# A change to a kernel

A Trainium2 kernel in Tile. Each change is traced through the code before it is run; then its result is given, and at the end why.

## The inputs

From the reference program:

~~~python
D_MODEL = 2048
BATCH = 1
SEQ = 512
DEPTH = 2
CTX_LEN = 256
GRID_W = 64
EPS = 1e-6
NEG = -1e30
N_MOD = 3
A_HEADS = 4
A_DK = 128
A_DV = 128
A_WIDTH = A_HEADS * A_DV
B_HEADS = 4
B_DH = 128
B_WIDTH = B_HEADS * B_DH
C_Q_HEADS = 8
C_KV_HEADS = 2
C_DH = 128
C_WIDTH = C_Q_HEADS * C_DH
MIX_WIDTH = A_WIDTH + B_WIDTH + C_WIDTH
CHUNK = 64
CONV_WIDTH = 3
ATTN_BLOCK = 128
WINDOW = 128
ROPE_BASE = 10000.0
ROPE_AXIS_DIM = C_DH // 2
PROJ_LAYOUT = (
    ('a_q', A_HEADS * A_DK), ('a_f_fwd', A_HEADS * A_DK), ('a_f_bwd', A_HEADS * A_DK),
    ('a_i', A_WIDTH), ('a_gate', A_WIDTH),
    ('b_q', B_WIDTH), ('b_k', B_WIDTH), ('b_v', B_WIDTH), ('b_o', B_WIDTH),
    ('b_gates', 4 * B_HEADS), ('b_z', B_WIDTH),
    ('c_q', C_WIDTH), ('c_k', C_KV_HEADS * C_DH), ('c_v', C_KV_HEADS * C_DH), ('c_z', C_WIDTH),
)
PROJ_WIDTH = 3 * A_HEADS * A_DK + 2 * A_WIDTH + 5 * B_WIDTH + 4 * B_HEADS + 2 * C_WIDTH + 2 * C_KV_HEADS * C_DH
_drawn_inputs = setup_inputs
def setup_inputs(seed: int = 0) -> dict:
    key = jax.random.key(seed)
    ks = jax.random.split(key, 16)
    nrm = jax.random.normal
    x = nrm(ks[0], (BATCH, SEQ, D_MODEL), jnp.float32)
    c = nrm(ks[1], (BATCH, D_MODEL), jnp.float32)
    ctx = nrm(ks[2], (BATCH, CTX_LEN, D_MODEL), jnp.float32)
    c_ctx = nrm(ks[3], (D_MODEL,), jnp.float32)
    w_mod = nrm(ks[4], (DEPTH, D_MODEL, N_MOD * D_MODEL), jnp.float32) * D_MODEL ** -0.5
    b_mod = 0.02 * nrm(ks[5], (DEPTH, N_MOD * D_MODEL), jnp.float32)
    g_pre = 1.0 + 0.05 * nrm(ks[6], (DEPTH, D_MODEL), jnp.float32)
    g_post = 1.0 + 0.05 * nrm(ks[7], (DEPTH, D_MODEL), jnp.float32)
    w_in = nrm(ks[8], (DEPTH, D_MODEL, PROJ_WIDTH), jnp.float32) * D_MODEL ** -0.5
    hgrn_lb_logits = nrm(ks[9], (DEPTH, 2 * A_HEADS * A_DK), jnp.float32)
    mlstm_conv_w = nrm(ks[10], (DEPTH, CONV_WIDTH, 2 * B_WIDTH), jnp.float32) * CONV_WIDTH ** -0.5
    i_bias = 0.1 * nrm(ks[11], (DEPTH, 2, 1, B_HEADS), jnp.float32)
    f_bias = 3.0 + 3.0 * jax.random.uniform(ks[12], (DEPTH, 2, 1, B_HEADS), jnp.float32)
    mlstm_gate_bias = jnp.concatenate([i_bias, f_bias], axis=2).reshape(DEPTH, 4 * B_HEADS)
    attn_sink = nrm(ks[13], (DEPTH, C_Q_HEADS), jnp.float32)
    w_out = nrm(ks[14], (DEPTH, MIX_WIDTH, D_MODEL), jnp.float32) * MIX_WIDTH ** -0.5
    return {'x': x, 'c': c, 'ctx': ctx, 'c_ctx': c_ctx, 'w_mod': w_mod, 'b_mod': b_mod,
            'g_pre': g_pre, 'g_post': g_post, 'w_in': w_in, 'hgrn_lb_logits': hgrn_lb_logits,
            'mlstm_conv_w': mlstm_conv_w, 'mlstm_gate_bias': mlstm_gate_bias,
            'attn_sink': attn_sink, 'w_out': w_out}
def setup_inputs(seed=0):
    import zlib
    import numpy as np
    out = dict(_drawn_inputs(seed))
    spreads = {}
    factors = {'hgrn_lb_logits': 4.815, 'attn_sink': 8.0}
    for name, (base, spread) in spreads.items():
        noise = np.random.default_rng([zlib.crc32(name.encode()), seed]).standard_normal(out[name].shape)
        drawn = base * np.exp(spread * noise) if base else spread * noise
        out[name] = jnp.asarray(drawn.astype(out[name].dtype))
    for name, factor in factors.items():
        out[name] = (out[name] * factor).astype(out[name].dtype)
    return out
~~~

## The kernel

This version passes the check below. Parts that the changes do not touch are left out, as marked.

~~~python
from contextlib import ExitStack, nullcontext
import numpy as np
import concourse.bass as bass
import concourse.tile as tile
from concourse import mybir
F32 = mybir.dt.float32
F32R = mybir.dt.float32r
I32 = mybir.dt.int32
AF = mybir.ActivationFunctionType
ALU = mybir.AluOpType
AX = mybir.AxisListType
P = 128
D = 2048
KT = 16
NL = 512
NC = 256
NT = NL + NC
XW = NL + 2 + NC
CO = NL + 2
DEPTH = 2
EPS = 1e-6
NEG = -1e30
SCALE = float(128.0 ** -0.5)
COLP = [0, 128, 256, 384, CO, CO + 128]
COLN = [0, 128, 256, 384, 512, 640]
FWD = [4, 5, 0, 1, 2, 3]
BWD = [5, 4, 3, 2, 1, 0]
def tile_names():
    names = []
    names.append("bg")
    for h in range(4):
        names += [f"aq{h}", f"af{h}", f"ab{h}", f"ai{h}", f"ag{h}"]
    for h in range(4):
        names += [f"bq{h}", f"bk{h}", f"bv{h}", f"bo{h}", f"bz{h}"]
    names += ["ck0", "ck1", "cv0", "cv1"]
    for h in range(4):
        names += [f"cq{h}", f"cz{h}"]
    names += [f"cq{h}" for h in range(4, 8)] + [f"cz{h}" for h in range(4, 8)]
    return names
NAMES = tile_names()
TIDX = {n: i for i, n in enumerate(NAMES)}
LAST_CTX = {"bg"} | {f"{p}{h}" for p in ("af", "ab", "ai", "bk", "bv") for h in range(4)} | {
    "ck0", "ck1", "cv0", "cv1"}
def emit(tc, I, out, cfg=None, dbg=None):
# ... lines 45 to 49 left out
    V, S, G, T = nc.vector, nc.scalar, nc.gpsimd, nc.tensor
    const = ctx.enter_context(tc.tile_pool(name="const", bufs=1))
    xp = ctx.enter_context(tc.tile_pool(name="xp", bufs=1))
    wp = ctx.enter_context(tc.tile_pool(name="wp", bufs=4))
    psP = ctx.enter_context(tc.tile_pool(name="psP", bufs=2, space=bass.MemoryType.PSUM))
    psW = ctx.enter_context(tc.tile_pool(name="psW", bufs=1, space=bass.MemoryType.PSUM))
    psS = ctx.enter_context(tc.tile_pool(name="psS", bufs=2, space=bass.MemoryType.PSUM))
    def sps(n, name):
        return psS.tile([P, 512], F32, tag="s", name=name)[:, 0:n]
    def dump(name, ap):
        if dbg is not None and name in dbg:
            nc.sync.dma_start(dbg[name], ap)
    def cload(name, shape):
        t = const.tile(shape, F32, name="c_" + name)
        nc.sync.dma_start(t, I[name])
        return t
    cc = cload("cc", [P, KT, 2])
    one = const.tile([P, 1], F32, name="one")
    V.memset(one, 1.0)
    rb = const.tile([P, XW], F32, name="rb")
# ... lines 70 to 74 left out
    C_ = {}
    def early_consts():
        for name, shape in (("sel", [P, 2]), ("bmod", [P, DEPTH, 48]), ("gpre", [P, DEPTH, KT]),
                            ("sel8", [P, 8])):
            C_[name] = cload(name, shape)
    def late_consts():
        for name, shape in (("gpost", [P, DEPTH, KT]), ("ident", [P, P]), ("lbl", [P, DEPTH, 8]),
                            ("convw", [P, DEPTH, 8, 3]), ("gbias", [P, DEPTH]), ("sink", [P, DEPTH, 8]),
                            ("amask", [P, 7, 64]), ("cmask", [P, 2, P])):
            C_[name] = cload(name, shape)
        C_["nsink"] = const.tile([P, DEPTH, 8], F32, name="nsink")
        V.tensor_scalar(out=C_["nsink"], in0=C_["sink"], scalar1=-1.0, scalar2=None, op0=ALU.mult)
    lbt = const.tile([P, 2, 8], F32, name="lbt")
    lb_mx = const.tile([P, 8], F32, name="lb_mx")
    lb_e = const.tile([P, 2, 8], F32, name="lb_e")
# ... lines 90 to 102 left out
    def rsqrt_cols(pool, ss, n, mult, tag):
        r = pool.tile([P, 8], F32, tag=tag + "r", name=tag + "r")[:, 0:n]
        y = pool.tile([P, 8], F32, tag=tag + "y", name=tag + "y")[:, 0:n]
        t = pool.tile([P, 8], F32, tag=tag + "t", name=tag + "t")[:, 0:n]
        V.tensor_scalar(out=r, in0=ss, scalar1=mult, scalar2=EPS, op0=ALU.mult, op1=ALU.add)
        h = pool.tile([P, 8], F32, tag=tag + "h", name=tag + "h")[:, 0:n]
# ... lines 109 to 118 left out
    def token_rstd(pool, acc, n, dst, d0s, tag, later=False):
        ps = sps(n, "ssps")
        for j in range(n):
            T.matmul(ps[:, j:j + 1], acc[:, j * P:j * P + P], one, start=True, stop=True)
        ss = pool.tile([P, 8], F32, tag=tag + "s", name=tag + "s")
        V.tensor_copy(ss[:, 0:n], ps)
        y = rsqrt_cols(pool, ss[:, 0:n], n, 1.0 / D, tag)
        def spread():
            for d0, js in zip(d0s, (range(0, min(n, 4)), range(4, n))):
                if not len(js):
                    continue
                w = sps(len(js) * P, "rbps")
                for i, j in enumerate(js):
                    T.matmul(w[:, i * P:i * P + P], y[:, j:j + 1].to_broadcast([P, P]), C_["ident"],
                             start=True, stop=True)
                V.tensor_copy(dst[:, d0:d0 + len(js) * P], w)
# ... lines 135 to 137 left out
    def stage(src, n=512, pri=False):
        t = wp.tile([P, 512], F32, tag="st", name="st", bufs=7)
        nc.sync.dma_start(t[:, 0:n], src)
        return t
    modt = [const.tile([P, 48, 2], F32, name=f"modt{l}") for l in range(DEPTH)]
    gs = [const.tile([P, KT, 2], F32, name=f"gs{l}") for l in range(DEPTH)]
    gg = [const.tile([P, KT, 2], F32, name=f"gg{l}") for l in range(DEPTH)]
    shh = [const.tile([P, KT, 2], F32R, name=f"shh{l}") for l in range(DEPTH)]
    shl = [const.tile([P, KT, 2], F32R, name=f"shl{l}") for l in range(DEPTH)]
    sc2 = const.tile([P, KT, 2], F32, name="sc2")
    scs = const.tile([P, 512], F32, name="scs")
    mo = const.tile([P, 512], F32, name="mo")
    def emit_mod(l, n, slots=(), between=None):
        ps = sps(512, "modps")
        for kt in range(KT):
            if kt == 8 and between is not None:
                between()
            if kt < len(slots):
# ... lines 156 to 168 left out
    def emit_mods(l, third, g, slots=(), side=True):
        if side or g == 0:
            mods_ps[:] = [sps(512, "modps")]
        ps = mods_ps[0]
        for i in range(2):
            kt = 2 * g + i
            ws = []
            for j in range(4):
# ... lines 177 to 180 left out
                else:
                    ws.append(stage(src))
            prev = None
            for j in (3, 2, 1, 0) if side else range(4):
                with tc.issue_after(prev) if side and prev is not None else nullcontext():
                    prev = T.matmul(ps[32 * j:32 * j + 32, :], scs[:, 32 * kt:32 * kt + 32], ws[j],
                                    start=(i == 0 and (side or g == 0)), stop=(i == 1 and (side or g == 7)),
                                    tile_position=(0, 32 * j)).ins
        if not side and g < 7:
            return
        if g == 0 or not side:
            V.tensor_copy(mo, ps)
        else:
# ... lines 194 to 234 left out
    XP = (NL + 2, NC + 2)
    xs = [[None] * KT, [None] * KT]
    def new_x(kt):
        for o in range(2):
            xs[o][kt] = [xp.tile([P, XP[o]], F32R, tag=f"x{o}{c}{kt}", name=f"x{o}{c}{kt}") for c in "hl"]
    prio = [True]
    def urgent():
        return tc.high_priority() if prio[0] else nullcontext()
    def load_w(src, pool=None, bufs=4):
        with urgent():
            raw = wp.tile([P, 4, P], F32, tag="raw", name="raw", bufs=4)
            nc.sync.dma_start(raw, src)
            hi = (pool or wp).tile([P, 4, P], F32R, tag="hi", name="hi", bufs=bufs)
            lo = (pool or wp).tile([P, 4, P], F32R, tag="lo", name="lo", bufs=bufs)
            S.copy(out=hi, in_=raw)
            V.tensor_tensor(out=lo, in0=raw, in1=hi.bitcast(F32), op=ALU.subtract)
        return hi, lo
    class Proj:
        def __init__(self, src, segs, wide=False, outs=None):
            self.src, self.segs, self.outs, self.lead = src, segs, outs, False
            if outs is not None:
                self.ps = None
            elif wide:
                self.ps = psW.tile([P, 1024], F32, tag="w", name="pp")
            else:
                self.ps = psP.tile([P, 1024], F32, tag="p", name="pp")
        def load(self, q):
            self.w = load_w(self.src[q])
        def mm(self, kt, first, last_):
            for i, (w, j) in enumerate(((0, 0), (0, 1), (1, 0))):
                for k, (o, x0, n, p0) in enumerate(self.segs):
                    dst = self.ps[:, p0:p0 + n] if self.outs is None else self.outs[k][0]
                    T.matmul(dst, self.w[w][:, kt % 4, :], xs[o][kt][j][:, x0:x0 + n],
                             start=(first and i == 0 and (self.outs is None or self.outs[k][1])),
                             stop=(last_ and i == 2 and (self.outs is None or self.outs[k][2])))
    def run_proj(projs, before=None, order=(0, 1, 2, 3), then=None, by_kt=True):
        for q in order:
            if before is not None:
                before(q)
            for p in projs:
                p.load(q)
            if then is not None:
                then(q)
            kts = range(4 * q, 4 * q + 4)
            for kt, p in [(kt, p) for kt in kts for p in projs] if by_kt else [(kt, p) for p in projs for kt in kts]:
                p.mm(kt, kt == 4 * order[0], kt == 4 * order[3] + 3)
    SEG_C = ((1, 0, NC + 2, NL),)
    SEG_L = ((0, 0, NL, 0),)
    SEG_ALL = SEG_L + SEG_C
    SEG_EARLY = SEG_L + ((1, 2, NC, CO),)
    SEG_LAT = ((0, 0, 256, 256), (0, 256, 258, 512))
    PACE = ({"c": 0.7, "a": 0.2, "b": 1.2}, {"c": 0.3, "a": 0, "b": 0.5})
    LAST = (2, 3, 0, 1)
    DIRECT = 7
    def split_part(o, kt, d0, n, src, scale=None):
        h, lo = (x[:, d0:d0 + n] for x in xs[o][kt])
        if scale is None:
            a = S.copy(out=h, in_=src)
            v = V.tensor_tensor(out=lo, in0=src, in1=h.bitcast(F32), op=ALU.subtract)
        else:
            a = S.activation(out=h, in_=src, func=AF.Copy, scale=scale)
            v = V.scalar_tensor_tensor(out=lo, in0=src, scalar=scale, in1=h.bitcast(F32),
                                       op0=ALU.mult, op1=ALU.subtract)
        return a.ins, v.ins
    def put_shift(l, kt, o):
        d0 = (NL, 0)[o]
        for x, sh in zip(xs[o][kt], (shh, shl)):
            V.tensor_copy(x[:, d0:d0 + 2], sh[l][:, kt, :].bitcast(F32))
    EARLY = ["ck0", "cv0", "cq0", "cz0", "cq1", "cz1"]
    def emit_start(U, E_, Z, PAIR, small, make_early):
# ... lines 305 to 308 left out
        sg = const.tile([P, KT, 2], F32, name="sgc")
# ... lines 310 to 314 left out
        def third(i, j):
            if j == 0:
                two[i] = PAIR(i, "mw").rearrange("p a b -> p (a b)")
            return two[i][:, 512 * j:512 * j + 512]
        def spare(q):
            x0 = [lambda t=f"x0{c}{k}": xp.tile([P, XP[0]], F32, tag=t, name="mw")[:, 0:512]
                  for k in range(4 + 4 * q, KT) for c in "hl"]
            one_ = [lambda: U(10, "mw")[:, 0:512]] + [lambda: Z("mw")[:, 0:512] for _ in range(2)]
            pairs = [lambda i=i, j=j: third(i, j) for i in range(3) for j in range(3)]
            return (one_ + pairs, x0, x0 + one_, pairs)[q]
        parts = list(range(8))
        lv = []
        def half(j):
            if j == 0:
                lv.append(small("lvc", 1280, 1))
            return lv[0][:, 512 * j:512 * j + 512]
        more = [lambda i=i, j=j: third(i, j) for i in range(3) for j in range(3)] + [
            lambda j=j: half(j) for j in range(2)]
        def shift_part(q):
            if parts:
                g = parts.pop(0)
                emit_mods(0, 0, g, more[8 * g:8 * g + 8], side=False)
        def part(q):
            emit_mod(0, 4 + q, slots=spare(q), between=early_consts if q == 0 else None)
            if q == 2:
                late_consts()
        def inputs(q):
            for kt in range(4 * q, 4 * q + 4):
                new_x(kt)
                x = U((5, 7, 8)[kt % 4], "xs") if kt % 4 < 3 else small("lvc", 1280, 1)
                nc.sync.dma_start(x[:, 0:NT], I["xin"][kt])
                for o, (s0, d0, n) in enumerate(((0, 0, NL), (NL, 2, NC))):
# ... lines 347 to 358 left out
        pa, pb = (psP.tile([P, 1024], F32, tag="p", name="pp") for _ in range(2))
        pw = psW.tile([P, 1024], F32, tag="w", name="pp")
# ... lines 361 to 364 left out
        ps = [Proj(I["win"][0, TIDX[nm]], SEG_EARLY, outs=o) for nm, o in zip(EARLY, outs)]
        prio[0] = False
        part(0)
        run_proj(ps, then=inputs)
        early_dst = make_early()
        for i, nm in enumerate(EARLY):
            if i < 4:
                src = [o[0] for o in outs[i]]
            else:
                p = Proj(I["win"][0, TIDX[nm]], SEG_EARLY)
                run_proj([p], shift_part)
                src = [p.ps[:, 0:NL], p.ps[:, CO:XW]]
            with tc.high_priority():
                for c0, x in zip((0, CO), src):
                    n = x.shape[1]
                    V.tensor_tensor(out=early_dst[nm][:, c0:c0 + n], in0=x, in1=rb[:, c0:c0 + n], op=ALU.mult)
        prio[0] = True
        for kt in range(KT):
            put_shift(0, kt, 1)
        V.tensor_copy(shs[:, 0:512].rearrange("p (k w) -> p k w", w=32)[:, :, 0:2], modt[0][:, 0:KT, :])
        for names in (EARLY[0:4], EARLY[4:]):
            n = len(names)
            w = psW.tile([P, 1024], F32, tag="w", name="shps")
            ps = [w[:, 0:P], w[:, 512:512 + P]] + [sps(P, "shps") for _ in range(n - 2)]
            so = wp.tile([P, 512], F32, tag="st", name="so", bufs=7)
# ... lines 390 to 403 left out
    def run_units(l, last, up, mods):
# ... lines 405 to 408 left out
        def U(i, name):
            return up.tile([P, 776], F32, tag=f"u{i}", name=name)
        def PAIR(i, name):
            return up.tile([P, 2, 776], F32, tag=f"p{i}", name=name)
        def Z(name):
            return up.tile([P, 776], F32, tag="z", name=name, bufs=2)
        def E_(name):
            return up.tile([P, 776], F32, tag="e", name=name, bufs=2)
        def small(tag, n, bufs=2):
            return up.tile([P, n], F32, tag=tag, name=tag, bufs=bufs)
        def is_lat(nm):
            return last and nm not in LAST_CTX
        def proj(nm):
            if nm in early:
# ... lines 423 to 425 left out
            p = Proj(I["win"][l, TIDX[nm]], SEG_LAT if is_lat(nm) else SEG_ALL)
            if l == 0 and gate:
                emit_mods(0, 2, gate.pop(0))
            pace = PACE[l].get(nm[0], 0) if nm != "bg" else 0
            def mod_step(q):
                calls[0] += 0 if gate else pace
                while calls[0] >= 1 and mods and not gate:
                    calls[0] -= 1
                    add_mod(*mods.pop(0))
            run_proj([p], mod_step, order=LAST if nm == "bz3" else (0, 1, 2, 3))
            return p
        def evac(nm, p, dst, extra=None, bias=True):
            with tc.high_priority():
                return evac_(nm, p, dst, extra, bias)
        def biases(nm, z):
            return [(slice(c0, c0 + n), z[:, NL + j:NL + j + 1])
                    for j, (c0, n) in enumerate(((0, NL), (CO, NC))) if j == 0 or not is_lat(nm)]
        def evac_(nm, p, dst, extra, bias):
            if nm in early:
# ... lines 445 to 452 left out
            for cs, b in biases(nm, dst) if bias else ():
                if extra is None:
                    V.tensor_scalar(out=dst[:, cs], in0=dst[:, cs], scalar1=b, scalar2=None, op0=ALU.add)
                else:
# ... lines 457 to 459 left out
        def silu_bias(nm, z):
            e = E_("sg")
            for cs, b in biases(nm, z):
                S.activation(out=e[:, cs], in_=z[:, cs], func=AF.Sigmoid, bias=b)
                V.scalar_tensor_tensor(out=z[:, cs], in0=z[:, cs], scalar=b, in1=e[:, cs],
                                       op0=ALU.add, op1=ALU.mult)
        def width(nm):
            return NL if is_lat(nm) else XW
        def silu_inplace(z, w, mul=None):
            e = E_("sg")
            S.activation(out=e[:, 0:w], in_=z[:, 0:w], func=AF.Sigmoid)
            if mul is None:
                V.tensor_tensor(out=z[:, 0:w], in0=z[:, 0:w], in1=e[:, 0:w], op=ALU.mult)
            else:
                V.scalar_tensor_tensor(out=z[:, 0:w], in0=z[:, 0:w], scalar=mul, in1=e[:, 0:w],
                                       op0=ALU.mult, op1=ALU.mult)
        def to_tokens(src, dst, chunks, width_=P):
            two = isinstance(dst, list) and len(dst) == 2
            dst = dst if isinstance(dst, list) else [dst]
            for i, g in enumerate((chunks[0:4], chunks[4:6])):
                if not g:
                    continue
                t, c0 = (dst[i], g[0]) if two else (dst[0], 0)
                d = t[:, 0:(g[-1] + 1 - c0) * width_].rearrange("p (c w) -> p c w", w=width_)
                ps = sps(len(g) * P, "tps")
                for j, c in enumerate(g):
                    T.transpose(ps[:, j * P:j * P + P], src[:, COLP[c]:COLP[c] + P], C_["ident"])
                S.copy(out=d[:, g[0] - c0:g[0] - c0 + len(g), 0:P], in_=ps.rearrange("p (c w) -> p c w", w=P))
        ALLC = [0, 1, 2, 3, 4, 5]
        OUTC = [0, 1, 2, 3] if last else ALLC
        nout = len(OUTC)
        def to_mixed(tok, gate, kt):
            w = psW.tile([P, 1024], F32, tag="w", name="mixps")
# ... lines 493 to 495 left out
            V.tensor_tensor(out=m[:, 0:NL], in0=w[:, 0:NL], in1=gate[:, 0:NL], op=ALU.mult)
            if not last:
                V.tensor_tensor(out=m[:, NL:NT], in0=w[:, NL:NT], in1=gate[:, CO:XW], op=ALU.mult)
            n = nout * P
            if kt == DIRECT:
                for o, d0, s0, n_ in ((1, 2, NL, NC), (0, 0, 0, NL)):
                    if o == 0 or not last:
                        tail[:] = split_part(o, kt, d0, n_, m[:, s0:s0 + n_])
            if kt != DIRECT or dbg is not None:
                nc.sync.dma_start(mixd[l][kt][:, 0:n], m[:, 0:n])
        def token_norm(tok):
            ss = small("ss", 8)
            for c in OUTC:
                j_ = small("sqj", P, 1)
                S.activation(out=j_, in_=tok[:, c * P:c * P + P], func=AF.Square,
                             accum_out=ss[:, c:c + 1])
            rs = rsqrt_cols(up, ss[:, 0:nout], nout, 1.0 / 128.0, "tn")
            t3 = tok[:, 0:nout * P].rearrange("p (c w) -> p c w", w=P)
            V.tensor_tensor(out=t3, in0=t3, in1=rs.unsqueeze(2).to_broadcast([P, nout, P]), op=ALU.mult)
        gT = up.tile([P, 2, 6, 4, 4], F32, name="gT")
        crb = up.tile([P, 48], F32, name="crb")
        def b_gates():
            p = proj("bg")
            z = evac("bg", p, Z("zg"), extra=C_["gbias"][:, l:l + 1])
            L = E_("Lg")
# ... lines 521 to 524 left out
            F_, M_ = U(8, "Fg"), U(9, "Mg")
# ... lines 526 to 529 left out
                    def rd(t, a):
                        x = t[a:a + 32, s0:s0 + n]
                        return x[:, ::-1] if rev else x
# ... lines 533 to 549 left out
            A_, B_ = U(11, "Ag"), Z("Bg")
            WI, WS = E_("WI"), E_("WS")
# ... lines 552 to 555 left out
            NB = U(5, "NB")
            PK = [U(7, "PF"), U(8, "PB")]
            for d, (r0, rev) in enumerate(((0, False), (64, True))):
                for s0, d0, n in ((0, NL, NC), (NC, 0, NL)):
                    def rd(t):
                        x = t[r0:r0 + 32, s0:s0 + n]
                        return x[:, ::-1] if rev else x
# ... lines 563 to 578 left out
        def mixed(t, c0, n, b, two=776):
            ap = [tuple(t.ap[0]), (2 * b, n // (2 * b)), (b + two, 2), (1, b)]
            ap = ap[0:1] + [x for x in ap[1:] if x[1] > 1]
            return bass.AP(tensor=t.tensor, offset=t.offset + c0, ap=ap)
        def blocks(t, c0, b, o0, o1, one_=False):
            ap = [tuple(t.ap[0]), (2 * b, 128 // b), (o1 - o0, 2), (0 if one_ else 1, b)]
            return bass.AP(tensor=t.tensor, offset=t.offset + c0 + o0, ap=ap)
        def unit_a(h):
# ... lines 587 to 607 left out
            AT = U(7, "AT")
# ... lines 609 to 613 left out
            for gi, (c0, chunks) in enumerate(((CO, (4, 5)), (0, (0, 1)), (256, (2, 3)))):
                sc = chunks[0] in OUTC
                g = slice(c0, c0 + 256)
                if sc:
# ... lines 618 to 620 left out
                    lv = psW.tile([P, 1024], F32, tag="w", name="lv")
                    scores = []
                    def score(prev, slot, km, qm, swap=0):
                        for i in range(2):
                            for c in range(2):
                                o = i * 512 + slot * 64
                                t0, t1 = i * P + 64 * c, i * P + 64 * (c ^ swap)
                                with tc.issue_after(prev) if prev is not None else nullcontext():
                                    prev = T.matmul(lv[64 * c:64 * c + 64, o:o + 64], km[:, t0:t0 + 64],
                                                    qm[:, t1:t1 + 64], start=True, stop=True,
                                                    tile_position=(0, 64 * c)).ins
                        return prev
                    score(None, 6, km, qm)
                    V.tensor_tensor(out=Q2[:, ::-1, g], in0=q[:, g].unsqueeze(1).to_broadcast([P, 2, 256]),
# ... lines 635 to 651 left out
                if sc:
                    prev = None
                    for x in scores[::-1]:
                        prev = score(prev, *x)
                    for i, c in enumerate(chunks):
                        tm = small("tm", 448, 1)
# ... lines 658 to 696 left out
            w = psW.tile([P, 1024], F32, tag="w", name="aops")
            prev = None
            for c in OUTC:
                ps, cs = w[:, c * P:c * P + P], slice(COLP[c], COLP[c] + P)
                prods = [(Q_[:, cs], St[d][order[d].index(c)]) for d, Q_ in enumerate((Qf, Qb))]
                prods = [x for x in prods if x[1] is not None] + [(AT[:, c * P:c * P + P], vt[:, c * P:c * P + P])]
                with tc.issue_after(prev) if prev is not None else nullcontext():
                    for i, (a_, b_) in enumerate(prods):
                        prev = T.matmul(ps, a_, b_, start=(i == 0), stop=(i == len(prods) - 1)).ins
            for c0 in (0, 512):
                if c0 < nout * P:
# ... lines 708 to 711 left out
        def conv(z, dst, nm, i):
            segs = ((0, NL),) if is_lat(nm) else ((0, NL), (CO, NC))
            w = width(nm)
            V.tensor_scalar(out=dst[:, 0:w], in0=z[:, 0:w], scalar1=C_["convw"][:, l, i, 1:2], scalar2=None,
                            op0=ALU.mult)
            for s, n in segs:
                V.scalar_tensor_tensor(out=dst[:, s + 1:s + n], in0=z[:, s:s + n - 1],
                                       scalar=C_["convw"][:, l, i, 0:1], in1=dst[:, s + 1:s + n],
                                       op0=ALU.mult, op1=ALU.add)
                V.scalar_tensor_tensor(out=dst[:, s:s + n - 1], in0=z[:, s + 1:s + n],
                                       scalar=C_["convw"][:, l, i, 2:3], in1=dst[:, s:s + n - 1],
                                       op0=ALU.mult, op1=ALU.add)
        def unit_b(h):
            bb = []
            QK = PAIR(0, "bqk")
            KB = PAIR(1, "bkb")
# ... lines 728 to 737 left out
            WT = [U(8, "WTf"), U(9, "WTb")]
            w = psW.tile([P, 1024], F32, tag="w", name="stps")
# ... lines 740 to 753 left out
            KW = bb
# ... lines 755 to 758 left out
            VO = PAIR(2, "bvo")
# ... lines 760 to 820 left out
            for g in (OUTC[0:4], OUTC[4:6]):
                if not g:
                    continue
                n = len(g) * P
# ... lines 825 to 834 left out
        def rope(z, cosT, sinT):
            t = E_("rope")
            V.tensor_tensor(out=t[0:64, 0:NL], in0=z[64:P, 0:NL], in1=sinT[64:P], op=ALU.mult)
            V.tensor_tensor(out=t[64:P, 0:NL], in0=z[0:64, 0:NL], in1=sinT[0:64], op=ALU.mult)
            V.tensor_tensor(out=z[:, 0:NL], in0=z[:, 0:NL], in1=cosT, op=ALU.mult)
            V.tensor_tensor(out=z[:, 0:NL], in0=z[:, 0:NL], in1=t[:, 0:NL], op=ALU.add)
        def halves(z, i, name, w):
            t = up.tile([P, 2, 776], F32R, tag=f"p{i}", name=name)
            S.copy(out=t[:, 0, 0:w], in_=z[:, 0:w])
            V.tensor_tensor(out=t[:, 1, 0:w], in0=z[:, 0:w], in1=t[:, 0, 0:w].bitcast(F32), op=ALU.subtract)
            return t
        def every(t, c0, step, n, w=P):
            return bass.AP(tensor=t.tensor, offset=t.offset + c0, ap=[tuple(t.ap[0]), (step, n), (1, w)])
        def attend(h, cs, q, kr, vt, m):
            n_ = len(cs)
            ps = psW.tile([P, 1024], F32, tag="w", name="scps")
# ... lines 851 to 865 left out
            mx, bi, su, si = (sm[:, 2 * i:2 * i + n_] for i in range(4))
            if n_ == 2 and ns[0] == ns[1]:
                V.tensor_reduce(out=mx, in_=ps.rearrange("p (c k) -> p c k", c=2), axis=AX.X, op=ALU.max)
            else:
# ... lines 870 to 900 left out
        def unit_c():
            CS = PAIR(1, "cs")
# ... lines 903 to 905 left out
            def values(g):
                nm = f"cv{g}"
                z = evac(nm, proj(nm), None if nm in early else U(5, "zcv"))
                if g == 0 or not last:
                    ts = [small("lvc", 1280, 1)[:, 0:NT]]
                else:
                    ts = [wp.tile([P, 512], F32, tag="st", name="cvt", bufs=7)[:, 0:n] for n in (NL, NC)]
                to_tokens(z, ts, ALLC)
                return [t[:, c:c + P] for t in ts for c in range(0, t.shape[1], P)]
            vts = []
            for h in range(8):
                g = h // 4
                if h % 4 == 0:
                    nm = f"ck{g}"
                    z = evac(nm, proj(nm), None if nm in early else U(7, "zck"))
                    rope(z, cosT, sinT)
                    kr = halves(z, 0, "ckr", XW)
                    vt = vts.pop(0) if vts else values(g)
                    if f"cv1" in ready:
                        vts.append(values(1))
                nm, zn = f"cq{h}", f"cz{h}"
                q = evac(nm, proj(nm), None if nm in early else U((7, 5)[h % 2], "cq"))
                rope(q, cosT, sinT)
                q = halves(q, 2, "cqr", width(nm))
                m = evac(zn, proj(zn), None if zn in early else U(10 + h % 2, "cz"), bias=False)
                silu_bias(zn, m)
                for cs in ((0, 3), (1,), (2,)) if last else ((0, 3), (1, 4), (2, 5)):
                    attend(h, cs, q, kr, vt, m)
                nc.sync.dma_start(mixd[l][8 + h][:, 0:NL], m[:, 0:NL])
                if not last:
                    nc.sync.dma_start(mixd[l][8 + h][:, NL:NT], m[:, CO:XW])
        if l == 0:
            def make_early():
                early.update({"ck0": Z("zck"), "cv0": Z("zcv"), "cq0": U(7, "cq"), "cz0": U(10, "cz"),
                              "cq1": U(5, "cq"), "cz1": U(11, "cz")})
                return early
            emit_start(U, E_, Z, PAIR, small, make_early)
            emit_lb()
        unit_c()
        b_gates()
        for h in range(4):
            unit_a(h)
        for h in range(4):
            unit_b(h)
        while gate:
            emit_mods(0, 2, gate.pop(0))
        while mods:
            add_mod(*mods.pop(0))
    ready = {}
    tail = []
    def project_mid(l, pp):
        passes = ((1, 2, NL, NC, 1), (0, 0, 0, 256, 0), (0, 256, 256, 256, 0))
        order = LAST
        def load_pass(i):
            o, d0, s0, n, v = passes[i]
            for q in order:
                for kt in range(4 * q, 4 * q + 4):
                    if kt != DIRECT:
                        split_part(o, kt, d0, n, stage(mixd[l][kt][:, s0:s0 + n], n)[:, 0:n])
        load_pass(0)
        with tc.issue_after(tail[0]), tc.issue_after(tail[1]):
            for i in range(1, len(passes)):
                load_pass(i)
        def sums(n, tag):
            acc = pp.tile([P, n], F32, tag=tag, name=tag, bufs=2 + (tag == "accn"))
            def add(src, first):
                if first:
                    S.activation(out=acc, in_=src, func=AF.Square)
                else:
                    sq = pp.tile([P, n], F32, tag="sq" + tag, name="sq", bufs=2)
                    S.activation(out=sq, in_=src, func=AF.Square)
                    return V.tensor_tensor(out=acc, in0=acc, in1=sq, op=ALU.add)
            return acc, add
        def project(i, hook=None):
            o, d0, s0, n, v = passes[i]
            acc, add = sums(n, "acc")
            ys = []
            for g in ([[0, 1, 2, 3]] if i == 0 else []) + [[j] for j in range(4 * (i == 0), KT)]:
                seg = ((o, d0, n, 0),)
                if len(g) > 1:
                    ps = [psP.tile([P, 1024], F32, tag="p", name="pp") for _ in range(2)]
                    pr = [Proj(I["wout"][l, j], seg, outs=((ps[j // 2][:, 512 * (j % 2):512 * (j % 2) + n],
                                                            True, True),)) for j in g]
                else:
                    pr = [Proj(I["wout"][l, j], seg, wide=(i == 0 and g[0] == 4)) for j in g]
                run_proj(pr, order=order, by_kt=False)
                for j, p in zip(g, pr):
                    res = p.ps[:, 0:n] if p.outs is None else p.outs[0][0]
                    y = pp.tile([P, n], F32, tag=f"y{i % 2}_{j}", name=f"y{i % 2}_{j}")
                    with tc.high_priority():
                        S.activation(out=y, in_=res, func=AF.Copy, scale=gg[l][:, j, v:v + 1])
                        done = add(res, j == 0)
                    ys.append(y)
                if hook is not None:
                    with tc.issue_after(done.ins) if done is not None else nullcontext():
                        hook(g[-1])
            return ys, acc
        def norm(i, acc):
            n = passes[i][3]
            rby = pp.tile([P, n], F32, tag="rby", name="rby", bufs=2)
            return rby, token_rstd(const, acc, n // P, rby, (0, 0), "rs", True)
        def residual(i, kt, y, rby, add=None):
            o, d0, s0, n, v = passes[i]
            V.tensor_tensor(out=y, in0=y, in1=rby, op=ALU.mult)
            xr = pp.tile([P, n], F32, tag="xr", name="xr", bufs=12)
            nc.sync.dma_start(xr, I["xin"][kt][:, s0:s0 + n])
            V.tensor_tensor(out=y, in0=y, in1=xr, op=ALU.add)
            split_part(o, kt, d0, n, y, gs[l + 1][:, kt, v:v + 1])
            if i != 1:
                put_shift(l + 1, kt, o)
            add(y, kt == 0)
            if v == 0:
                nc.sync.dma_start(x1d[kt][:, s0:s0 + n], y)
        nxt = [None] * len(passes)
        def finish(i, ys, acc):
            nxt[i], add = sums(256, "accn")
            st = {}
            def step(j):
                if "kt" not in st:
                    st["rby"], st["spread"] = norm(i, acc)
                    st["kt"] = 0
                else:
                    if st["kt"] == 0:
                        st["spread"]()
                    for _ in range(2 if j < KT - 1 else KT):
                        if st["kt"] < KT:
                            residual(i, st["kt"], ys[st["kt"]], st["rby"], add)
                            st["kt"] += 1
            return step
        hook = None
        for i in range(len(passes)):
            hook = finish(i, *project(i, hook))
        for i in range(2):
            token_rstd(const, nxt[i], 2, rb, ((CO, 0)[i], 0), "rs")
        hook(0)
        seg = [(o, d0, n, p0) for (o, d0, s0, n, v), p0 in zip(passes, (NL, 0, 256))]
        seg[0] = (1, 0, NC + 2, NL)
        lead = [(nm, Proj(I["win"][l + 1, TIDX[nm]], seg[0:2], wide=(i == 2)))
                for i, nm in enumerate(("ck0", "cv0", "cv1"))]
        for i, (_, p) in enumerate(lead):
            run_proj([p])
            p.segs, p.lead = seg[2:3], i < 2
            if i == 0:
                hook(KT - 1)
        with tc.high_priority():
            sp = token_rstd(const, nxt[2], 2, rb, (256, 0), "rs", True)
        for i, (_, p) in enumerate(lead):
            run_proj([p])
            if i == 0:
                sp()
        ready.update(lead)
    def project_last(l, pp):
        kts = [kt for q in LAST for kt in range(4 * q, 4 * q + 4)]
        for kt in kts:
            if kt != DIRECT:
                split_part(0, kt, 0, NL, stage(mixd[l][kt][:, 0:NL]))
        gps = sps(P, "ggps")
        T.transpose(gps[0:KT, :], gg[l][:, :, 0], C_["ident"])
        grow = pp.tile([KT, P], F32, name="grow")
        S.copy(out=grow, in_=gps[0:KT, :])
        nc.sync.dma_start(ggd, grow)
        ggr = pp.tile([P, D], F32, name="ggr")
        nc.sync.dma_start(ggr, ggd.rearrange("a b -> (a b)").unsqueeze(0).to_broadcast([P, D]))
        x1t = {}
        def residual_tokens(kt):
            src = [stage(x1d[kt + b]) for b in range(2)]
            for half in range(2):
                ps = sps(512, "xtps")
                for i in range(2):
                    for b in range(2):
                        c = 2 * half + i
                        T.transpose(ps[:, (2 * i + b) * P:(2 * i + b + 1) * P], src[b][:, c * P:c * P + P], C_["ident"])
                for i in range(2):
                    t = xp.tile([P, XP[1]], F32, tag=f"x1{'hl'[i]}{kt + half}", name="x1t")[:, 0:256]
                    S.copy(out=t, in_=ps[:, 256 * i:256 * i + 256])
                    x1t[2 * half + i, kt // 2] = t
        ys = [pp.tile([P, D], F32, name=f"yt{c}") for c in range(4)]
        ssq = [pp.tile([P, 4], F32, name=f"ssq{c}") for c in range(4)]
        unit = [0]
        def banks(cs, end):
            out_ = []
            if end:
                out_ = [p.tile([P, 1024], F32, tag=t, name="pp")[:, 0:512] for p, t in ((psW, "w"), (psP, "p"))]
                return dict(zip(cs, out_))
            for a in range(0, len(cs), 2):
                wide = unit[0] % 3 == 2
                unit[0] += 1
                t = (psW if wide else psP).tile([P, 1024], F32, tag="w" if wide else "p", name="pp")
                out_ += [t[:, 0:512], t[:, 512:1024]]
            return dict(zip(cs, out_))
        def finish(c):
            ss = pp.tile([P, 1], F32, tag="ssum", name="ssum", bufs=2)
            V.tensor_reduce(out=ss, in_=ssq[c], axis=AX.X, op=ALU.add)
            rs = rsqrt_cols(pp, ss, 1, 1.0 / D, f"rs{c}")
            for g in range(4):
                for a in range(2):
                    y = ys[c][:, 512 * g + 256 * a:512 * g + 256 * a + 256]
                    V.scalar_tensor_tensor(out=y, in0=y, scalar=rs, in1=x1t[c, 2 * g + a], op0=ALU.mult, op1=ALU.add)
                nc.sync.dma_start(out[c * P:c * P + P, 512 * g:512 * g + 512], ys[c][:, 512 * g:512 * g + 512])
        n = [0]
        for g in range(4):
            for cs in ((0, 1), (2, 3)) if g == 3 else ((0, 1, 2, 3),):
                ps = banks(cs, g == 3 and cs[0] == 2)
                def mm(c, kt, w):
                    for i, (a, b) in enumerate(((0, 0), (0, 1), (1, 0))):
                        T.matmul(ps[c], xs[0][kt][a][:, c * P:c * P + P], w[b].rearrange("p a b -> p (a b)"),
                                 start=(kt == kts[0] and i == 0), stop=(kt == kts[-1] and i == 2))
                def evac(c):
                    with tc.high_priority():
                        sq = pp.tile([P, 512], F32, tag="sqj", name="sqj")
                        S.activation(out=sq, in_=ps[c], func=AF.Square, accum_out=ssq[c][:, g:g + 1])
                        V.tensor_tensor(out=ys[c][:, 512 * g:512 * g + 512], in0=ps[c],
                                        in1=ggr[:, 512 * g:512 * g + 512], op=ALU.mult)
                    if g == 3:
                        finish(c)
                rest = []
                for k, kt in enumerate(kts):
                    src = I["wlast"][g, kt].rearrange("p (a b) -> p a b", a=4)
                    w = load_w(src, *((pp, 3) if n[0] % 2 and (g or k >= 8) else ()))
                    n[0] += 1
                    if k < (9 if g == 3 and cs[0] == 2 else 12):
                        for c in cs:
                            mm(c, kt, w)
                    else:
                        rest.append((kt, w))
                for c in cs:
                    for kt, w in rest:
                        mm(c, kt, w)
                    if g == 3 and c >= 2:
                        evac(c)
                for c in cs:
                    if not (g == 3 and c >= 2):
                        evac(c)
                if g < 2:
                    for kt in range(8 * g, 8 * g + 8, 2):
                        residual_tokens(kt)
    for l in range(layers):
        last = l == DEPTH - 1
        mods = [(i, 4 * third + j, kt) for i, third in (((1, 0), (1, 1)), ((1, 2),))[l]
                for j in range(4) for kt in range(KT)]
        with tc.tile_pool(name=f"unit{l}", bufs=1, reuse_waits="tile") as up:
            run_units(l, last, up, mods)
        with tc.tile_pool(name=f"post{l}", bufs=1, reuse_waits="tile") as pp:
            (project_last if last else project_mid)(l, pp)
    ctx.close()
def rope_tables():
    t = np.arange(NL)
    inv = (np.float32(10000.0) ** (-np.arange(0, 64, 2, dtype=np.float32) / np.float32(64))).astype(np.float32)
    row = (t // 64).astype(np.float32)[:, None] * inv[None]
    col = (t % 64).astype(np.float32)[:, None] * inv[None]
    ang = np.concatenate([row, col], axis=1).astype(np.float32).T
    cos, sin = np.cos(ang).astype(np.float32), np.sin(ang).astype(np.float32)
    return (np.ascontiguousarray(np.concatenate([cos, cos], 0)),
            np.ascontiguousarray(np.concatenate([sin, -sin], 0)))
def a_masks():
    s = np.arange(P)[:, None] % 64
    t = np.arange(64)[None, :]
    out = np.zeros((P, 7, 64), np.float32)
    for i, b in enumerate((32, 16, 8, 4, 2, 1)):
        out[:, i] = (s // (2 * b) == t // (2 * b)) & (s // b != t // b)
    out[:, 6] = s == t
    return out
def c_masks():
    q = np.arange(P)[:, None]
    k = np.arange(P)[None, :]
    return np.ascontiguousarray(np.stack(
        [np.where(k >= q, 0.0, NEG), np.where(k <= q, 0.0, NEG)], axis=1).astype(np.float32))
ROPE_PERM = np.concatenate([np.arange(0, 32), np.arange(64, 96), np.arange(32, 64), np.arange(96, 128)])
def win_columns():
    o = {}
    start = 0
    for n, w in (("aq", 512), ("af", 512), ("ab", 512), ("ai", 512), ("ag", 512), ("bq", 512),
                 ("bk", 512), ("bv", 512), ("bo", 512), ("bg", 16), ("bz", 512), ("cq", 1024),
                 ("ck", 256), ("cv", 256), ("cz", 1024)):
        o[n] = start
        start += w
    cols = []
    for nm in NAMES:
        if nm == "bg":
            c = -np.ones(P, np.int64)
            for quad, first in ((0, 0), (1, 4), (2, 8), (3, 12)):
                c[32 * quad:32 * quad + 4] = o["bg"] + first + np.arange(4)
        else:
            c = o[nm[:2]] + P * int(nm[2:]) + np.arange(P)
            if nm[:2] in ("cq", "ck"):
                c = c[ROPE_PERM]
        cols.append(c)
    return np.stack(cols)
def host_arrays(x, c, ctx, c_ctx, w_mod, b_mod, g_pre, g_post, w_in, hgrn_lb_logits, mlstm_conv_w,
                mlstm_gate_bias, attn_sink, w_out):
    f = lambda a: np.ascontiguousarray(np.asarray(a))
    a = {}
    xt, ct = np.asarray(x)[0].T, np.asarray(ctx)[0].T
    a["xin"] = f(np.concatenate([xt, ct], axis=1).reshape(KT, P, NT))
    cc = np.stack([np.asarray(c)[0], np.asarray(c_ctx)], axis=1)
    a["cc"] = f(cc.reshape(KT, P, 2).transpose(1, 0, 2))
    wm = np.asarray(w_mod).reshape(DEPTH, KT, P, 12, 512)
    a["wmod"] = f(wm.transpose(0, 3, 1, 2, 4))
    a["bmod"] = f(np.asarray(b_mod).reshape(DEPTH, 48, P).transpose(2, 0, 1))
    a["gpre"] = f(np.asarray(g_pre).reshape(DEPTH, KT, P).transpose(2, 0, 1))
    a["gpost"] = f(np.asarray(g_post).reshape(DEPTH, KT, P).transpose(2, 0, 1))
    cols = win_columns()
    nt = len(NAMES)
    wi = np.asarray(w_in)
    w = np.zeros((DEPTH, nt, KT, P, P), wi.dtype)
    wr = wi.reshape(DEPTH, KT, P, wi.shape[2])
    for i in range(nt):
        ok = cols[i] >= 0
        w[:, i][..., ok] = wr[..., cols[i][ok]]
    a["win"] = np.ascontiguousarray(w.reshape(DEPTH, nt, 4, 4, P, P).transpose(0, 1, 2, 4, 3, 5))
    wo = np.asarray(w_out).reshape(DEPTH, 4, 4, P, KT, P)
    a["wout"] = f(wo[:DEPTH - 1].transpose(0, 4, 1, 3, 2, 5))
    a["wlast"] = f(np.asarray(w_out)[DEPTH - 1].reshape(KT, P, 4, 512).transpose(2, 0, 1, 3))
    a["lbl"] = f(np.asarray(hgrn_lb_logits).reshape(DEPTH, 8, P).transpose(2, 0, 1))
    cw = np.asarray(mlstm_conv_w).reshape(DEPTH, 3, 8, P)
    a["convw"] = f(cw.transpose(3, 0, 2, 1))
    gb = np.asarray(mlstm_gate_bias)
    g = np.zeros((P, DEPTH), gb.dtype)
    for quad in range(4):
        g[32 * quad:32 * quad + 4] = gb[:, 4 * quad:4 * quad + 4].T
    a["gbias"] = g
    a["sink"] = f(np.broadcast_to(np.asarray(attn_sink)[None], (P, DEPTH, 8)))
    sel = np.zeros((P, 2), np.float32)
    for j in range(4):
        sel[32 * j, 0] = sel[32 * j + 1, 1] = 1.0
    a["sel"] = sel
    sel8 = np.zeros((P, 8), np.float32)
    for j in range(8):
        sel8[32 * (j // 2) + j % 2, j] = 1.0
    a["sel8"] = sel8
    a["ident"] = np.eye(P, dtype=np.float32)
    a["amask"] = a_masks()
    a["cmask"] = c_masks()
    a["cosT"], a["sinT"] = rope_tables()
    return a
def kernel(**inputs):
    import concourse.bacc as bacc
    from concourse.bass_utils import run_bass_kernel_spmd
    arrays = host_arrays(**inputs)
    nc = bacc.Bacc("TRN2", target_bir_lowering=False, num_devices=1)
    I = {k: nc.dram_tensor(f"in_{k}", v.shape, mybir.dt.from_np(v.dtype), kind="ExternalInput").ap()
         for k, v in arrays.items()}
    out = nc.dram_tensor("out_0", (NL, D), F32, kind="ExternalOutput").ap()
    with tile.TileContext(nc, schedule_with_timeline_sim=True) as tc:
        emit(tc, I, out)
    r = run_bass_kernel_spmd(nc, [{f"in_{k}": v for k, v in arrays.items()}], core_ids=[0])
    y = r.results[0]["out_0"]
    return np.ascontiguousarray(y)[None]
~~~

## The check

Each version is built for the chip and then run in the instruction-level simulator with its race detector on. The run must end, and the outputs must be finite and agree with the reference within bounds. A version can fail by a data race, a semaphore race, a deadlock, NaN or inf, wrong values, a read of memory that it has not written, or a refusal by the build. The simulator fills memory that was never written with NaN and refuses most reads of bytes that still belong to an earlier tile. Tile gives a tile its slot at its first write; tiles of one tag take their slots in the order in which the code first writes them, while other ready work may be reordered; a deadlock over slots is found when the kernel is built.

## Change 1, to the kernel above

~~~diff
--- before.py
+++ after.py
@@ -1108,8 +1108,9 @@
                 ps = banks(cs, g == 3 and cs[0] == 2)
                 def mm(c, kt, w):
                     for i, (a, b) in enumerate(((0, 0), (0, 1), (1, 0))):
-                        T.matmul(ps[c], xs[0][kt][a][:, c * P:c * P + P], w[b].rearrange("p a b -> p (a b)"),
+                        x = T.matmul(ps[c], xs[0][kt][a][:, c * P:c * P + P], w[b].rearrange("p a b -> p (a b)"),
                                  start=(kt == kts[0] and i == 0), stop=(kt == kts[-1] and i == 2))
+                    return x.ins
                 def evac(c):
                     with tc.high_priority():
                         sq = pp.tile([P, 512], F32, tag="sqj", name="sqj")
@@ -1123,14 +1124,17 @@
                     src = I["wlast"][g, kt].rearrange("p (a b) -> p a b", a=4)
                     w = load_w(src, *((pp, 3) if n[0] % 2 and (g or k >= 8) else ()))
                     n[0] += 1
-                    if k < (9 if g == 3 and cs[0] == 2 else 12):
+                    if k < (10 if g == 3 and cs[0] == 2 else 12):
                         for c in cs:
                             mm(c, kt, w)
                     else:
                         rest.append((kt, w))
+                prev = None
                 for c in cs:
                     for kt, w in rest:
-                        mm(c, kt, w)
+                        with tc.issue_after(prev) if prev is not None and g == 3 else nullcontext():
+                            end = mm(c, kt, w)
+                    prev = end
                     if g == 3 and c >= 2:
                         evac(c)
                 for c in cs:
~~~

### Trace

1. The diff, in order.
   - Hunk 1: `mm` binds each matmul to `x` and returns `x.ins`. Operands, `start` and `stop` are untouched.
   - Hunk 2a: for `g == 3`, `cs == (2, 3)`, the limit goes from 9 to 10. This concerns tags `hi` and `lo` of `wp` (4 slots) and `pp` (3 slots), and the length of `rest`.
   - Hunk 2b: `prev` and `end` are added, and in `g == 3` the second column's held matmuls come under `tc.issue_after(prev)`. This touches PE order over `ps[c]`.

2. Names and handles. `T.matmul(...).ins` is already the form used in `score` and `emit_mods`. The loop in `mm` always makes three trips, so `x` is bound, to the `(1, 0)` product. `rest` holds 4 entries (k = 12..15) or 6 (k = 10..15), never none, so `end` is bound before `prev = end`. `prev` is reset to None in each `(g, cs)` pass. `nullcontext` is imported. The immediate calls ignore the return value.

3. Which pool takes each load? `n[0]` rises 16 per pass: g = 0, 1, 2 give 48, g = 3 first pass 64. Every pass starts even, so for g = 3 odd k goes to `pp` with 3 buffers and even k to `wp` with 4.

4. Could the new edge and the slots form a cycle in the last pass? The held set is 10, 11, 12, 13, 14, 15.
   - `pp` needs 11, 13, 15: three live tiles in three slots. The slot for 15 is the one of k = 9. With the limit at 10, `mm(2, 9)` and `mm(3, 9)` both run in the immediate loop, outside any edge, so that slot is released without help from column 3's held work.
   - `wp` needs 10, 12, 14: three in four slots. 14 takes the slot of 6, also immediate.
   
   Thus all six loads can land before column 2's last matmul, and column 3 may follow it.

5. A count to settle: at the old limit 9 the held odd entries were 9, 11, 13, 15, four tiles in three `pp` slots. Load 15 then waited for `mm(3, 9)`, which the code writes after `mm(2, 15)`. There the two columns had no edge, wrote different banks, and the scheduler could take ready `mm(3, 9)` first. Under the new edge that would be a cycle: `mm(2, 15)` needs load 15, load 15 needs `mm(3, 9)`, and `mm(3, 9)` follows `mm(2, 15)`. Moving the limit to 10 takes 9 out of `rest`, so the cycle has no member left.

6. First pass of g = 3, `cs == (0, 1)`: held 12, 13, 14, 15, two per pool. 15 takes the slot of 9 and 14 that of 6, both immediate. Column 1 follows `mm(0, 15)`. The next pass's k = 0 takes the `wp` slot of 8, k = 2 that of 10, k = 4 that of 12. The last waits for `mm(1, 12)`, which depends on no later load. In `pp`, k = 1 takes 11's slot and k = 3 takes 13's, again waiting backwards only.

7. `raw` has 4 slots, released after `S.copy` and the subtraction, which read no PSUM. Could `evac(2)` block column 3? It has no matmul among its printed lines, and it lies outside the `with`. It reads `ps[2]`, from `psW`, while column 3 writes a `psP` tile: separate banks. The Trainium skill's PSUM page warns of two engines in one bank and quadrant; here the evacuation is in another bank from the PE stream, and Tile orders it behind column 2's last write. The body of `rsqrt_cols` is partly left out; the edge does not touch it.

8. Accumulation. For each column `start` falls on `kts[0]`, i = 0 and `stop` on `kts[-1]`, i = 2, each met once: k = 0..9 immediate, 10..15 held, sixteen in all. No kt is skipped or doubled by the limit. Each column has a full bank of its own, so one column's start flag clears no bits of the other, as the Trainium skill's PSUM page defines the zero region.

9. Does a NoSync edge remove a wait? Both ends are on TensorE, whose matmuls, by the Trainium skill's TensorE page, start and complete in program order. The edge only adds an order; data waits on the weights remain Tile's. g < 3 takes `nullcontext`, so those passes are unaltered. `residual_tokens` runs only for g < 2, so its transposes stand earlier and wait on no edge here.

10. Weighing. No new memory, operand or index appears. The riskiest change is column 3's held matmuls queued behind column 2's last, closed by `k < (10 ...` leaving three held tiles for three `pp` slots, exactly full. The forecast is that the build finds no cycle and the outputs agree.

Verdict before the run: it passes the check (chance of passing: 94 in 100).

### Result

The version passed the check.

## Why change 1 passed

A near version deadlocked:

~~~text
DeadlockException: Deadlock detected!
Tile hi_30800 (needed by I-30802, InstTensorCopy from kernel.py::249) is waiting for a slot of tag 'hi' (without tag= or offset=, a tile's tag is its name) of pool 'post1' (bufs=3); all of that tag's slots are held by hi_30764, hi_30776, hi_30788.
If the tiles on a line above must be live at the same time, raise bufs= for their tag or give some of them another tag.
  line 1253, in kernel: with tile.TileContext(nc, schedule_with_timeline_sim=True) as tc:
~~~

From that version to this one:

~~~diff
--- before.py
+++ after.py
@@ -1125,5 +1125,5 @@
                     w = load_w(src, *((pp, 3) if n[0] % 2 and (g or k >= 8) else ()))
                     n[0] += 1
-                    if k < (9 if g == 3 and cs[0] == 2 else 12):
+                    if k < (10 if g == 3 and cs[0] == 2 else 12):
                         for c in cs:
                             mm(c, kt, w)
~~~

The place most likely to break was the last pass (`g == 3`, `cs == (2, 3)`), where `tc.issue_after(prev)` puts column 3's held matmuls behind column 2's last one. A held weight tile is released only after column 3 has used it, so column 2 must never need a load that waits for such a release.

Odd `n[0]` takes its `hi` and `lo` from `pp` with 3 buffers. `n[0]` is 64 at the start of this pass, so odd k go there. With `k < (10 ...`, the held odd entries are 11, 13 and 15: three tiles for three slots. The load for 15 reuses the slot of k = 9, whose two `mm` calls (three matmuls each) stand in the immediate loop, outside the edge.

The near version has 9 on that line. Then 9, 11, 13 and 15 are held. Its message says a fourth `hi` tile of pool 'post1' (bufs=3) waits while three tiles hold every slot. Likely these are 15 against 9, 11 and 13: column 2's last product needs 15, 15 needs column 3's use of 9, and the edge puts that use after column 2's last product.

That a tile's slot frees only after its last use is how Tile releases a tile; the message shows only that three earlier tiles still hold the slots.

On a chip. No chip run of this version is shown, and a pass in the simulator leaves that open.

The trace in hindsight. The forecast was right. Steps 4 and 5 decided it: three held tiles in three slots at limit 10, four at limit 9, and the cycle step 5 predicted is the deadlock in the near version's message. Recounted, 48 at the start of `g == 3`, 64 at the last pass and the held sets all agree with the code. The result settles the doubt whether exactly full slots suffice. Step 7 touches the left-out part of `rsqrt_cols`, but nothing rests on it.

To carry over. When an ordering edge puts one consumer's held work behind another's last use, count per pool tag the tiles held across both and compare with `bufs`: one more than the slots closes a cycle.
